# Two transformer layers: windowed attention, then dense latent attention, with gated mixing

A Trainium2 kernel in Tile, and a series of changes to it. Each change is traced through the code, then its result is given.

`phase_a1` normalises and projects the input, `phase_a2` runs windowed attention per 128-token block, and a `Post` pass applies the output projection, gates and residuals; `Latents`, `Gates`, `Dense` and a second `Post` do the same for the second layer. Values are split into an F32R part and its residue, and `mm3` sums three TensorE products of such pairs in PSUM. The SBUF blocks R, Z, X, Y, E and F are large tiles that `at` cuts into byte ranges, and rings hand the same ranges out again and again. Steps are put on a `Plan` with times, and semaphores are derived from the reads and writes in the order in which the code issues them, so that order decides which contents a reader of a reused range sees.

## The inputs

The reference program's inputs, by name, type and shape:

~~~text
x: float32 [1, 2048, 1024]
p: float32 [2, 1, 2048, 256]
norm_g: float32 [2, 1024]
a_w_in: float32 [1, 1024, 2560]
a_sink: float32 [1, 16]
a_w_out: float32 [1, 1024, 1024]
b_w_in: float32 [1, 1024, 1696]
b_q_norm: float32 [1, 384]
b_w_qb: float32 [1, 384, 1536]
b_kv_norm: float32 [1, 256]
b_w_kvb: float32 [1, 256, 2048]
b_w_out: float32 [1, 1024, 1024]
ple_w: float32 [2, 256, 1024]
ple_norm_g: float32 [2, 1024]
ple_w_gate: float32 [2, 1024, 1024]
final_norm_g: float32 [1024]
~~~

## The kernel

This version passes the check below. Parts that the changes do not touch are left out, as marked.

~~~python
import math
import concourse.bass as bass
import concourse.tile as tile
from concourse import mybir
from concourse._compat import with_exitstack
F32 = mybir.dt.float32
F32R = mybir.dt.float32r
AF = mybir.ActivationFunctionType
ALU = mybir.AluOpType
AX = mybir.AxisListType
ET = mybir.EngineType
ENGINES = {ET.PE, ET.Activation, ET.DVE, ET.Pool}
PSUM = bass.MemoryType.PSUM
DRAM = bass.MemoryType.DRAM
P = 128
D = 1024
T = 2048
NT = T // P
NC8 = D // P
TG = 512
NG = T // TG
HEADS = 16
EPS = 1e-6
W3 = 384
SCALE_A = 64 ** -0.5
SCALE_B = 96 ** -0.5
BLOCKS = {"R": (96, F32R), "Z": (32, F32R), "X": (16, F32R), "Y": (16, F32R), "E": (4, F32R), "F": (42.5, F32)}
MAXAT, EXPAT, EXPBY, DENAT_A, TURNAT, TURNBY, PARTAT, MIXAT, FINAT = 0.1, 4.5, 0.75, 0.5, 8.78, 1.33, 0.1, 3, 1.87
PLEAT, PLEBY, RESTAT, RESTBY = 0.6, 8, 0.2, 0.8
STLAG, PSLAG = 1.5, 1.19
US = 1 / 1.3
UNIT = 5.19
PS_X, PS_EV, PS_ST, PS_SS, PS_H, PS_P, PS_HS, PS_SB = 2.17, 0.61, 2.06, 6.29, 1.2, 3, 0.68, 6.5
L_FIRST, L_PACE, L_CUT = -32, 2.6, (9.44, 10.74, 22.24, 26.4, 32.24)
L_US, PS_SL = -0.33, 6.5
A_W1 = ((0, 1), (1, 2), (2, 4), (4, 8))
PREP, PLE_LD = 3, 12
PS_O1 = 8.09
PS_WL, PS_OL, PS_OL2, PS_HL, PS_R1, PS_R2 = 4, 4, 3.72, 3.96, 2.57, 3
L_LD, L_UL, L_KR, L_VS, L_QS, L_NS = 4, 4, 3, 1.8, 1.8, 1.8
G_WL, G_UL, G_R, G_ST = 4.5, 4.5, 3.5, 2.2
D_S, D_S2 = 0.02, 0.05
D_K0, D_KP, D_KM, D_Q, D_R2, D_V = 0.64, 3.7, 9.5, 8, 27, 19
D_LAT, D_RR, D_W = 19, 20, 21
SUMS = (3, 4.2, 5, 7.5, 10.5, 10.7, 13, 14)
G_W, G_U = (-15.79, -9, 2, 8), -9.81
PL_SUM = (4.5, 5.8, 6.6, 8, 9.5, 10.6)
VLAG, GATHAT, ACCAT, DENAT, RECIPAT = 4.3, 1.3, 1.4, 8.4, 13.4
KLAG, RLAG, OLAG, DLAG, ILAG = 1, 0.8, 1, 0.8, 0.6
KAT = (6, 12)
MXAT, LOWAT, EVAT, FOLDAT, ROWAT = 0.25, 0.3, 0.5, 8.4, 9.6
BASE = (1, 0, 0, 0, 0.5)
def pairs(blk, lo, n, step):
    return [((blk, lo + 2 * step * i), (blk, lo + 2 * step * i + step)) for i in range(n)]
SPOTS = (
    {
# ... lines 57 to 60 left out
    {
        "w0": [s for n, kb in (("R", 16), ("R", 40), ("Y", 0), ("Y", 8), ("R", 64), ("R", 72), ("R", 24), ("R", 32)) for s in pairs(n, kb, 1, 4)],
        "w1": pairs("X", 0, 2, 4) + pairs("R", 80, 2, 4),
        "o": (pairs("R", 0, 4, 2) + pairs("R", 48, 4, 2), pairs("Z", 0, 8, 2)),
    },
)
GATES = [45 + 10 * i for i in range(4)] + [(25 + i) * UNIT + 1 for i in range(4)]
E_W, E_O, E_P, E_M = (-16.54, -8.54, -0.54), -44.33, 4.77, ('mix', 'mix', 'mix', 'mix', 'mix', 'mix', 'mix', 'mix')
def early_tables():
    return (
    {
        "w": ([E_W[0], E_W[1], E_W[2], 5, 11, 17, 21, 25], GATES),
        "o": [(E_O + E_P * i, 2.5, i, E_M[i]) for i in range(8)],
        "renew": [(15, (("X", F32R), ("Y", F32R)))],
    },
    {
        "w": ([-4, 1, 5, 9, 13, 17, 21, 25], GATES),
        "o": [(-31 + 3.6 * i, 1.2, i, "dve") for i in range(8)],
        "renew": [(32 * UNIT + 1, (("Z", F32),))],
    },
)
def fv(ap):
    return ap.bitcast(F32)
class Ring:
    def __init__(self, k, *spots):
        self.k, self.spots, self.n = k, spots, 0
    def tile(self, shape, dtype=F32):
        self.n += 1
        return self.k.at(self.spots[(self.n - 1) % len(self.spots)], shape, dtype)
class Banks:
    def __init__(self, k, lo, hi):
        self.k, self.lo, self.hi, self.n = k, lo, hi, lo
    def next(self):
        b = self.n
        self.n = self.lo + (b + 1 - self.lo) % (self.hi - self.lo)
        return self.k.ps[:, b, :]
class Small:
    def __init__(self, k, lo, hi):
        self.k, self.at, self.hi, self.rings = k, lo, hi, {}
    def tile(self, key, n=1):
        if key not in self.rings:
            self.rings[key] = Ring(self.k, *(("F", self.at + i * n / 256) for i in range(4)))
            self.at += n / 64
            assert self.at <= self.hi
        return self.rings[key].tile([P, n])
class Plan:
    def __init__(self, k):
        self.k, self.steps = k, []
    def add(self, t, f, *args):
        self.steps.append((t, f, args))
# ... lines 111 to 114 left out
class K:
    def __init__(self, nc, tc, a, ctx):
        self.nc, self.tc, self.a = nc, tc, a
        self.pool = ctx.enter_context(tc.tile_pool(name="sb", bufs=1, reuse_waits="tile"))
        self.ident = self.pool.tile([P, P], F32, name="ident")
        self.ones = self.pool.tile([P, P], F32R, name="ones")
        self.rcol = self.pool.tile([P, NT], F32, name="rcol")
        self.gam = self.pool.tile([P, 5, NC8], F32, name="gam")
# ... lines 123 to 127 left out
        pp = ctx.enter_context(tc.tile_pool(name="banks", bufs=1, space=PSUM))
        self.ps = pp.tile([P, 8, 512], F32, name="ps")
        self.small = Small(self, 42, 42.5)
        dr = ctx.enter_context(tc.tile_pool(name="scratch", bufs=1, space=DRAM))
        mk = lambda n, s: dr.tile(s, F32, name=n)
# ... lines 133 to 137 left out
        self.a_o = mk("a_o", [D, T])
        self.ple = [mk("ple0", [D, T]), mk("ple1", [D, T])]
        self.h0 = [mk("h00", [D, T]), mk("h01", [D, T])]
        self.h1 = mk("h1", [D, T])
        self.sq = [mk(f"sq{i}", [T]) for i in range(5)]
        self.rs = [mk(f"rs{i}", [T]) for i in range(5)]
        self.b_c = mk("b_c", [2, 2, P, T])
        self.b_kr = mk("b_kr", [2, 32, T])
        self.b_z = mk("b_z", [D, T])
        self.b_q = mk("b_q", [HEADS // 2, 2, P, T])
        self.b_qr = mk("b_qr", [2, 4, P, T])
        self.b_v = mk("b_v", [HEADS, T, 2, 64])
        self.b_o = mk("b_o", [D, T])
        self.a_rden = mk("a_rden", [HEADS, T])
        self.b_den = mk("b_den", [HEADS, T])
        self.b_rden = mk("b_rden", [HEADS, T])
    def block(self, n, dt):
        self.blocks[n] = self.pool.tile([P, int(BLOCKS[n][0] * 256)], dt, name="blk" + n, tag="blk" + n)
    def at(self, spot, shape, dtype=F32):
        n, kb = spot
        lo, size = int(kb * 256), math.prod(shape[1:])
        assert lo + size <= BLOCKS[n][0] * 256, spot
        b = self.blocks[n]
        v = b[0 : shape[0], lo : lo + size]
        if dtype != b.dtype:
            v = v.bitcast(dtype)
        if len(shape) > 2:
            d = " ".join(f"d{i}" for i in range(len(shape) - 1))
            v = v.rearrange(f"p ({d}) -> p {d}", **{f"d{i}": s for i, s in enumerate(shape[1:])})
        return v
    def ring(self, *spots):
        return Ring(self, *spots)
    def fring(self, *kbs):
        return Ring(self, *(("F", kb) for kb in kbs))
    def banks(self, lo, hi):
        return Banks(self, lo, hi)
    def split_sbuf(self, src, hi, lo, pool_lo=True):
        nc = self.nc
        nc.scalar.copy(hi, src)
        eng = nc.gpsimd if pool_lo else nc.vector
        eng.tensor_tensor(out=lo, in0=src, in1=fv(hi), op=ALU.subtract)
    def split_psum(self, src, hi, lo):
        nc = self.nc
        nc.scalar.copy(hi, src)
        nc.vector.tensor_tensor(out=lo, in0=src, in1=fv(hi), op=ALU.subtract)
# ... lines 183 to 186 left out
    def root_start(self, ss, n, key):
        w = ss.shape[1]
        v, r, x = [self.small.tile(c + key, 4 if key == "p" else w)[:, :w] for c in "vrx"]
# ... lines 190 to 193 left out
    def root_table(self, vrx):
        self.nc.scalar.activation(vrx[1], vrx[0], AF.Sqrt)
    def root_end(self, vrx, out=None):
        nc, (v, r, x) = self.nc, vrx
        nc.vector.reciprocal(r, r)
# ... lines 199 to 203 left out
        return out
    def inverse_root(self, ss, n, key, out=None):
        vrx = self.root_start(ss, n, key)
        self.root_table(vrx)
        return self.root_end(vrx, out)
    def sum_split(self, acc):
        n = acc.shape[-1]
        self.acc = self.at(("E", 0), [P, n], F32R), self.at(("E", 2), [P, n], F32R)
        self.split_sbuf(acc, *self.acc, pool_lo=False)
    def sum_mm(self, ps):
        for n, x in enumerate(self.acc):
            self.nc.tensor.matmul(ps, lhsT=self.ones, rhs=x, start=(n == 0), stop=(n == 1))
        return ps
    def sum_out(self, ps, row, i, tg):
        self.nc.scalar.copy(row, ps[0:1, :])
        self.nc.scalar.dma_start(self.sq[i][tg * TG : (tg + 1) * TG].unsqueeze(0), row)
    def root_in(self, i, tg, key):
        ss = self.small.tile("s" + key, 4)
        self.nc.sync.dma_start(ss, self.sq[i][tg * TG : (tg + 1) * TG].rearrange("(t p) -> p t", p=P))
        return ss
    def root_out(self, r, i, tg):
        self.nc.sync.dma_start(self.rs[i][tg * TG : (tg + 1) * TG].rearrange("(t p) -> p t", p=P), r)
    def row_in(self, dst, i, lo, n):
        self.nc.sync.dma_start(dst, self.rs[i][lo : lo + n].unsqueeze(0).broadcast_to([P, n]))
    def mm3(self, out, pairs, first=True, last=True):
        mm = self.nc.tensor.matmul
        n = len(pairs)
        for i, ((lh, ll), (rh, rl)) in enumerate(pairs):
            mm(out, lhsT=lh, rhs=rh, start=(first and i == 0), stop=False)
            mm(out, lhsT=lh, rhs=rl, start=False, stop=False)
            mm(out, lhsT=ll, rhs=rh, start=False, stop=(last and i == n - 1))
    def bcast_load(self, dst, row):
        self.nc.sync.dma_start(dst, row.unsqueeze(0).broadcast_to([P, row.shape[0]]))
def phase_a1(k):
# ... lines 238 to 246 left out
    def pair(tg, j, acc, es=range(2)):
        tok = slice(tg * TG, (tg + 1) * TG)
        xt = xts.tile([P, 2, TG])
        lo, hi = (2 * j + es[0]) * P, (2 * j + es[-1] + 1) * P
        nc.sync.dma_start(xt[:, es[0] : es[-1] + 1], a["c_xT"][lo:hi, tok].rearrange("(c p) t -> p c t", p=P))
        for e in es:
            c = 2 * j + e
            k.split_scaled(xt[:, e], g[:, c : c + 1], uh[tg][:, c], ul[tg][:, c])
            sq = acc if c == 0 else xt[:, e]
            nc.scalar.activation(sq, xt[:, e], AF.Square)
            if c > 0:
                eng = nc.vector if tg == 0 else nc.gpsimd
                eng.tensor_tensor(out=acc, in0=acc, in1=sq, op=ALU.add)
    def norms(tg, acc):
        k.sum_split(acc)
        ps = k.sum_mm(sums.next())
        k.sum_out(ps, rows[tg][0:1], 0, tg)
        cols[tg] = k.inverse_root(k.root_in(0, tg, "p"), D, "p", k.small.tile("ca", 4))
        k.root_out(cols[tg], 0, tg)
        k.row_in(rows[tg], 0, tg * TG, TG)
    def weights(ch, blk, parts=((0, 4), (4, 8)), pool_lo=True):
        wh = k.at((blk, 0), [P, NC8, 256], F32R)
        wl = k.at((blk, 8), [P, NC8, 256], F32R)
        src = w_in[:, ch * 256 : (ch + 1) * 256].rearrange("(c p) n -> p c n", p=P)
        for lo, hi in parts:
            wf = stage.tile([P, 4, 256])[:, : hi - lo]
            nc.sync.dma_start(wf, src[:, lo:hi, :])
            k.split_sbuf(wf, wh[:, lo:hi, :], wl[:, lo:hi, :], pool_lo=(pool_lo or lo > 0))
        return wh, wl
    def product(w, s, tg, ps, cs=range(NC8)):
        wh, wl = w
        sl = slice(s * P, (s + 1) * P)
        k.mm3(ps, [((wh[:, c, sl], wl[:, c, sl]), (uh[tg][:, c, :], ul[tg][:, c, :])) for c in cs], cs[0] == 0, cs[-1] == NC8 - 1)
    def scaled(ps, tg, ring):
        t = ring.tile([P, TG])
        nc.vector.tensor_tensor(out=t, in0=ps, in1=rows[tg], op=ALU.mult)
        return t
    def hilo(ps, tg, dst_hi, dst_lo):
        t, h, l = scaled(ps, tg, ts), ehs.tile([P, TG], F32R), els.tile([P, TG], F32R)
# ... lines 286 to 288 left out
    def keys_out(ps, s, tg):
        row, tok = slice(s * P, (s + 1) * P), slice(tg * TG, (tg + 1) * TG)
        hilo(ps, tg, k.a_kh[row, tok], k.a_kl[row, tok])
    def values(w, t):
        wh, wl = w
        tg, lt = t // 4, slice(t % 4 * P, t % 4 * P + P)
        ps = mps.next()
        k.mm3(ps[:, :256], [((uh[tg][:, c, lt], ul[tg][:, c, lt]), (wh[:, c, :], wl[:, c, :])) for c in range(NC8)])
        vt = ts.tile([P, 4, 2, 64], F32R)
        r = cols[tg][:, t % 4 : t % 4 + 1]
        k.split_scaled(ps[:, :256].rearrange("p (g d) -> p g d", g=4), r, vt[:, :, 0, :], vt[:, :, 1, :])
        nc.scalar.dma_start(k.a_v[t * P : (t + 1) * P], fv(vt))
# ... lines 301 to 310 left out
    acc = accs.tile([P, TG])
    pss = [mps.next() for _ in range(2)]
    nc.scalar.copy(k.small.tile("warm"), fv(k.ones)[:, 0:1])
    pair(0, 0, acc, [0])
    wk = weights(4, "X", A_W1, pool_lo=False)
    pair(0, 0, acc, [1])
    for j in range(4):
        if j > 0:
            pair(0, j, acc)
        for s in range(2):
            product(wk, s, 0, pss[s], range(2 * j, 2 * j + 2))
    norms(0, acc)
    wv = weights(5, "Y")
    nc.sync.dma_start(k.ident, a["c_ident"])
    for tg in range(NG):
        if tg + 1 < NG:
            acc = accs.tile([P, TG])
            for j in range(4):
                pair(tg + 1, j, acc)
        for s in range(2):
            if tg > 0:
                pss[s] = mps.next()
                product(wk, s, tg, pss[s])
            keys_out(pss[s], s, tg)
        for t in range(4 * tg, 4 * tg + 4):
            values(wv, t)
            if t % 4 == 2 and tg + 1 < NG:
                norms(tg + 1, acc)
    for ch in range(4):
        w = weights(ch, "XY"[ch % 2])
        for s in range(2):
            for tg in range(NG):
                queries(w, ch, s, tg)
    for ch in range(3):
# ... lines 345 to 357 left out
    for s in range(2):
        ps = last.next()
        for cs in (range(0, 3), range(3, 6), range(6, 8)):
            rest.append((product, w, s, NG - 1, ps, cs))
        rest.append((gates, ps, 3, s, NG - 1))
    return rest
def phase_a2(k, plan, rest):
    nc, a = k.nc, k.a
    sets = [[k.at((blk, kb), sh, F32R) for kb, sh in zip((0, 8, 16), ([P, 4, 4 * P], [P, 4, 4 * P], [P, 4, 4, P]))]
            for blk in "RZ"]
    qas = k.ring(("R", 64), ("Z", 24))
    pwh, pwl = [k.at(("R", kb), [P, 2, 2, D], F32R) for kb in (24, 40)]
    phls = k.ring(*(("R", kb) for kb in (56, 58, 60, 62)), ("E", 0), ("E", 2))
    pbh, pbl = k.ring(*(("R", 72 + 2 * i) for i in range(6))), k.ring(*(("R", 84 + 2 * i) for i in range(6)))
    bias = {}
    pws, plos, pts, t1s = k.fring(0, 4), k.fring(0, 2, 4, 6), k.fring(8, 10), k.fring(38, 40)
    lgs_ = k.fring(*(18 + 1.5 * ((i + 4) % 13) for i in range(13)))
    rel = k.at(("F", 12), [P, W3])
    rss = k.fring(16, 16.5)
    small = Small(k, 17, 18)
    sink, sink_s = small.tile("sink", HEADS), small.tile("sink_s", HEADS)
    s_ps, t_ps, o_ps, p_ps = k.banks(0, 3), k.banks(3, 5), k.banks(5, 7), k.banks(7, 8)
    def setup():
        nc.sync.dma_start(rel, a["c_rel"])
        k.bcast_load(sink, a["a_sink"][0])
        nc.vector.tensor_scalar_mul(sink_s, sink, 1.0 / SCALE_A)
    def make_bias(blk, heads):
        k.block(blk, F32)
        for i, h in enumerate(heads):
            bias[h] = k.at((blk, 1.5 * i), [P, W3])
            nc.gpsimd.tensor_scalar_mul(bias[h], rel, -(2.0 ** (-8.0 * (h + 1) / HEADS)) / SCALE_A)
    def load_keys(b):
        k0, k1 = max(b - 1, 0), min(b + 3, NT)
        n = k1 - k0
        tok = slice(k0 * P, k1 * P)
        kk, kl, vv = sets[b // 2 % 2]
        for r0 in (0, 64):
            nc.sync.dma_start(fv(kk[r0 : r0 + 64, :, : n * P]), k.a_kh[:, tok].rearrange("(g r) t -> r g t", r=64))
            nc.sync.dma_start(fv(kl[r0 : r0 + 64, :, : n * P]), k.a_kl[:, tok].rearrange("(g r) t -> r g t", r=64))
        nc.sync.dma_start(fv(vv[:, :n]), k.a_v[tok].rearrange("(n p) g s d -> p n g (s d)", p=P))
        return k0, kk, kl, vv
    def ple_weight(i, c):
        pw = pws.tile([P, D])
        nc.sync.dma_start(pw, a["ple_w"][i][c * P : (c + 1) * P, :])
        k.split_sbuf(pw, pwh[:, i, c, :], pwl[:, i, c, :])
    pst = {}
    def ple_load(i, tg):
        for c in range(2):
            pt = pts.tile([P, TG])
            nc.sync.dma_start(pt, a["c_pT"][i][c * P : (c + 1) * P, tg * TG : (tg + 1) * TG])
            pst[i, tg, c] = pt
    def ple_split(i, tg, c):
        pt = pst[i, tg, c]
        ph, pl = phls.tile([P, TG], F32R), phls.tile([P, TG], F32R)
        k.split_sbuf(pt, ph, pl)
        pst[i, tg, c] = (ph, pl)
    def ple_block(i, tg, f, ring):
# ... lines 415 to 417 left out
        ot = plos.tile([P, TG])
        nc.scalar.copy(ot, ps)
        pst["o"] = ot
    def ple_store(i, tg, f):
        nc.sync.dma_start(k.ple[i][f * P : (f + 1) * P, tg * TG : (tg + 1) * TG], pst["o"])
    bst = {}
    def prep(b):
# ... lines 425 to 432 left out
        qa = qas.tile([P, HEADS, P], F32R)
# ... lines 434 to 436 left out
        bst[b] = (qa, small.tile("rd", HEADS), kk, kl, vv, k0 - base, nk, c0, w, keys)
    groups = [(b, g) for b in range(NT) for g in range(4)]
    gst = {}
    def score(n, j):
        b, g = groups[n]
        qa, rdb, kk, kl, vv, kb, nk, c0, w, keys = bst[b]
        h = 4 * g + j
        sp = s_ps.next()
        nc.tensor.matmul(sp[:, :w], lhsT=qa[:, h, :], rhs=kk[:, g, keys], start=True, stop=False)
        nc.tensor.matmul(sp[:, :w], lhsT=qa[:, h, :], rhs=kl[:, g, keys], start=False, stop=True)
        gst[n, "s", j] = sp
    def maxes(n, j):
        b, g = groups[n]
        c0, w = bst[b][7:9]
        if j == 0:
            gst[n] = ([], small.tile("mx", 4))
        lgs, mx = gst[n]
        h = 4 * g + j
        sp = gst.pop((n, "s", j))
        lg = lgs_.tile([P, W3])
        nc.vector.tensor_tensor_reduce(
            out=lg[:, :w], in0=sp[:, :w], in1=bias[h][:, c0 : c0 + w], scale=1.0,
            scalar=sink_s[:, h : h + 1], op0=ALU.add, op1=ALU.max, accum_out=mx[:, j : j + 1],
        )
        lgs.append(lg)
        if j == 3:
            nm, es = small.tile("nm", 4), small.tile("es", 4)
            nc.vector.tensor_scalar_mul(nm, mx, -SCALE_A)
            nc.vector.tensor_tensor(out=es, in0=sink[:, 4 * g : 4 * g + 4], in1=nm, op=ALU.add)
            gst[n] = (lgs, nm, es, small.tile("den", 4))
# ... lines 467 to 481 left out
    def turn(n, i):
# ... lines 483 to 486 left out
        gst[n, i] = (tp, pbh.tile([P, 512], F32R), pbl.tile([P, 512], F32R))
    def part(n, i):
        k.split_psum(*gst[n, i])
# ... lines 490 to 499 left out
    def finish(n):
# ... lines 501 to 503 left out
        t1 = t1s.tile([64, 512])
# ... lines 505 to 507 left out
        if g == 3:
            rp = t_ps.next()
            nc.tensor.transpose(rp[:HEADS, :P], rdb, k.ident)
            rs = rss.tile([HEADS, P])
# ... lines 512 to 559 left out
class Post:
    def __init__(self, k, layer, spots, o_dram, rden, z_dram, w_out, resid, out, early):
        self.k, self.layer, self.final = k, layer, layer == 1
        self.o_dram, self.rden, self.z_dram, self.resid, self.out = o_dram, rden, z_dram, resid, out
        self.srcs = (w_out, k.a["ple_w_gate"][layer])
        w0, w1, self.ospots = spots["w0"], spots["w1"], spots["o"]
        self.wspots = w0, w1 + w0[:4]
        halves = [((blk, kb), (blk, kb + 2)) for spot in w0[4:] for blk, kb in spot]
        self.hspots = self.ospots[0], halves
        self.stages = k.fring(*((4,) * early + (0, 4) * 8))
        two, rows, baccs = ((36, 38, 40), (30, 32), (28, 34)) if self.final else ((30, 32, 34), (36, 38), (28, 40))
        self.ins = [[("F", kb) for kb in kbs] for kbs in ((8, 10, 12), two, two if self.final else (0, 2, 14))]
        self.xrs, self.sqs, self.faccs, self.baccs = k.fring(18, 20, 22), k.fring(26), k.fring(24, 14), k.fring(*baccs)
        self.lasts = k.fring(4, 6)
        self.rows, self.gts, self.plts = k.fring(*rows), k.fring(18, 20, 22), k.fring(26, 14)
        self.spare = ("F", baccs[1])
        first = [("F", kb) for kb in (8, 10, 12, *two, 24, 16)]
        if self.final:
            self.hfs = first + [("Z", 2 * i) for i in range(16)] + first
        else:
# ... lines 580 to 584 left out
        self.gate_g = k.gam[:, 2 + layer]
    def renew(self, *blocks):
        for n, dt in blocks:
            self.k.block(n, dt)
    def w_load(self, n, f):
        wf = self.stages.tile([P, NC8, P])
        self.k.nc.sync.dma_start(wf, self.srcs[n][:, f * P : (f + 1) * P].rearrange("(c p) n -> p c n", p=P))
        self.st["w", n, f] = wf
    def w_split(self, n, f):
        k = self.k
        hi, lo = [k.at(s, [P, NC8, P], F32R) for s in self.wspots[n][f]]
        k.split_sbuf(self.st.pop(("w", n, f)), hi, lo, pool_lo=False)
        self.w[n][f] = (hi, lo)
    def o_load(self, tg, c):
        k, nc = self.k, self.k.nc
        tok = slice(tg * TG, (tg + 1) * TG)
        of, rt, zt = [k.at(s, [P, TG]) for s in self.ins[0 if c % 2 == 0 else 2 if tg == 0 else 1]]
        nc.sync.dma_start(of, self.o_dram[c * P : (c + 1) * P, tok])
        for i in range(2):
            nc.sync.dma_start(rt[64 * i : 64 * i + 64], self.rden[2 * c + i : 2 * c + i + 1, tok].broadcast_to([64, TG]))
        nc.sync.dma_start(zt, self.z_dram[c * P : (c + 1) * P, tok])
        self.st["of", tg, c] = of, rt, zt
    def o_gate(self, tg, c, how):
        nc = self.k.nc
        of, rt, zt = self.st["of", tg, c]
        one, two = {"pool": (nc.gpsimd, nc.gpsimd), "mix": (nc.gpsimd, nc.gpsimd), "dve": (nc.vector, nc.vector), "both": (nc.gpsimd, nc.vector)}[how]
        one.tensor_tensor(out=rt, in0=rt, in1=zt, op=ALU.mult)
        two.tensor_tensor(out=of, in0=of, in1=rt, op=ALU.mult)
    def o_cut(self, tg, c, how):
        k, nc = self.k, self.k.nc
        of = self.st.pop(("of", tg, c))[0]
        hi, lo = [k.at(s, [P, TG], F32R) for s in self.ospots[tg % 2][c]]
        if how == "pool":
            nc.gpsimd.tensor_copy(hi, of)
            nc.gpsimd.tensor_tensor(out=lo, in0=of, in1=fv(hi), op=ALU.subtract)
        else:
            k.split_sbuf(of, hi, lo, pool_lo=(how == "mix"))
        self.st["o", tg, c] = hi, lo
    def product(self, n, f, src, cols=TG, bank=False):
        hi, lo = self.w[n][f]
        ps = (self.sums if bank else self.mps).next()[:, :cols]
        self.k.mm3(ps, [((hi[:, c], lo[:, c]), src(c)) for c in range(NC8)])
        return ps
    def x_load(self, tg, f):
        xr = self.xrs.tile([P, TG])
        self.k.nc.sync.dma_start(xr, self.resid[f * P : (f + 1) * P, tg * TG : (tg + 1) * TG])
        self.st["x", tg, f] = xr
    def front(self, tg, f):
        self.st["f", tg, f] = self.product(0, f, lambda c: self.st["o", tg, c], bank=(tg == f == 0))
    def add(self, tg, f):
        xr = self.st["x", tg, f]
        self.k.nc.vector.tensor_tensor(out=xr, in0=self.st.pop(("f", tg, f)), in1=xr, op=ALU.add)
    def x_square(self, tg, f):
        self.square(1, tg, f, self.st["x", tg, f], self.faccs, self.sqs)
# ... lines 639 to 642 left out
    def square(self, i, g, f, x, accs, sqs):
        n = x.shape[-1]
        if f == 0:
            self.st["acc", i, g] = accs.tile([P, n])
        sq = self.st["acc", i, g] if f == 0 else sqs.tile([P, n])
        self.k.nc.scalar.activation(sq, x, AF.Square)
        self.st["sq", i, g, f] = sq
    def gather(self, i, g, f, eng="gpsimd"):
        acc, sq = self.st["acc", i, g], self.st.pop(("sq", i, g, f))
        if f > 0:
            getattr(self.k.nc, eng).tensor_tensor(out=acc, in0=acc, in1=sq, op=ALU.add)
    def sum_split(self, i, g):
        self.k.sum_split(self.st.pop(("acc", i, g)))
    def sum_mm(self, i, g):
        bank = self.sums.next()
        self.st["s"] = self.k.sum_mm(bank[:, : self.k.acc[0].shape[-1]])
    def sum_copy(self, i, g):
        n = self.st["s"].shape[-1]
        row = self.k.at(self.spare, [1, n]) if i == 1 else self.gts.tile([1, n])
        self.k.nc.scalar.copy(row, self.st["s"][0:1, :])
        self.st["sr"] = row
    def slot(self, i):
        return i + 2 * self.layer
    def span(self, i, g):
        lo, n = (g * TG, TG) if i == 1 else self.segs[g]
        return slice(lo, lo + n)
    def sum_out(self, i, g):
        self.k.nc.sync.dma_start(self.k.sq[self.slot(i)][self.span(i, g)].unsqueeze(0), self.st["sr"])
    def root_in(self, i, g):
        src = self.k.sq[self.slot(i)][self.span(i, g)].rearrange("(t p) -> p t", p=P)
        sp = self.span(i, g)
        ss = self.k.small.tile("sp", 4)[:, : (sp.stop - sp.start) // P]
        self.k.nc.sync.dma_start(ss, src)
        self.st["ss"] = ss
    def root(self, i, g, step):
# ... lines 678 to 681 left out
        else:
            out = self.k.rcol[:, 4 * g : 4 * g + 4] if i == 2 and not self.final else None
            self.st["r"] = self.k.root_end(self.st["root"], out)
    def root_out(self, i, g):
        dst = self.k.rs[self.slot(i)][self.span(i, g)].rearrange("(t p) -> p t", p=P)
        self.k.nc.sync.dma_start(dst, self.st["r"])
    def row_in(self, i, g):
        sp = self.span(i, g)
        row = (self.rows if i == 1 else self.lasts).tile([P, sp.stop - sp.start])
        self.k.row_in(row, self.slot(i), sp.start, sp.stop - sp.start)
        self.st["row", i, g] = row
# ... lines 693 to 705 left out
    def p_load(self, g, f):
        sp = self.span(2, g)
        pt = self.plts.tile([P, sp.stop - sp.start])
# ... lines 709 to 716 left out
    def mixin(self, g, f, step):
# ... lines 718 to 720 left out
        if step == 0:
            ps = self.st.pop(("b", g, f))
            gt = self.st["g", g, f] = self.gts.tile([P, ps.shape[-1]])
# ... lines 724 to 735 left out
    def h_store(self, g, f):
        self.k.nc.sync.dma_start(self.out[f * P : (f + 1) * P, self.span(2, g)], self.hv(g, f))
# ... lines 738 to 742 left out
    def turn(self, g, step):
# ... lines 744 to 748 left out
        elif step == 1:
            ps = self.st["s"]
            n = ps.shape[-1] // P
            ss, junk = k.small.tile("sp", 4)[:, :n], self.gts.tile([P, P])
# ... lines 753 to 769 left out
        else:
            row = self.lasts.tile([P, self.st["rowp"].shape[-1]])
# ... lines 772 to 787 left out
    def warm_root(self):
        k = self.k
        x = k.small.tile("sp", 4)[:, 0:1]
        k.nc.scalar.activation(x, k.ident[:, 0:1], AF.Sqrt)
    def sums_at(self, add, t, i, g):
        add(t, self.sum_split, i, g)
        steps = (
            (self.sum_mm,), (self.sum_copy,), (self.sum_out,), (self.root_in,),
            (self.root, 0), (self.root, 1), (self.root, 2), (self.root_out,),
        )
        for dt, (f, *args) in zip(SUMS, steps):
            add(t + dt, f, i, g, *args)
    def schedule(self, plan, base, tables):
        add = lambda t, f, *args: plan.add(base + t * US, f, *args)
        for t, f, args in tables:
            add(t, getattr(self, f), *args)
        for tg in range(NG):
            for f in range(NC8):
                t = (NC8 * tg + f) * UNIT
                te = t + UNIT + PS_EV
                add(t, self.front, tg, f)
                add(te - PS_X, self.x_load, tg, f)
                add(te, self.add, tg, f)
                add(te + 0.9, self.x_square, tg, f)
                add(te + 1.6, self.gather, 1, tg, f)
                add(te + PS_ST, self.x_store, tg, f)
                if tg > 0:
                    to = NC8 * (tg - 1) * UNIT + (PS_O1 + 3.4 * f if tg == 1 else 4.7 * f + 4)
                    add(to - PS_OL2, self.o_load, tg, f)
                    add(to, self.o_gate, tg, f, "both")
                    add(to + 1.9, self.o_cut, tg, f, "both")
            self.sums_at(add, NC8 * (tg + 1) * UNIT + PS_SS, 1, tg)
        t = NG * NC8 * UNIT
        for tg in range(NG):
            tb = t + NC8 * tg * UNIT
            add(tb - (PS_R1 if tg < NG - 1 else PS_R2), self.row_in, 1, tg)
            for f in range(NC8):
                th = tb - NC8 * UNIT + (0.5 + 0.8 * f if tg == 0 else 1.2 + 0.75 * f) * UNIT + PS_H
                add(th - PS_HL, self.h_load, tg, f)
                add(th, self.h_cut, tg, f)
# ... lines 828 to 873 left out
class Latents:
    NW = 672
# ... lines 876 to 888 left out
    def load(self, key, src):
        wf = self.stage.tile([P, D])
# ... lines 891 to 893 left out
    def w_load(self, c):
        self.load(c, self.k.a["b_w_in"][0][c * P : (c + 1) * P, 0 : self.NW])
# ... lines 896 to 899 left out
    def u_load(self, t):
        k = self.k
        xt = (self.stage if t < 2 else self.xts).tile([P, NC8, P])
        k.nc.sync.dma_start(xt, k.h1[:, t * P : (t + 1) * P].rearrange("(c p) t -> p c t", p=P))
        self.st["u", t] = xt
    def u_split(self, t):
        self.us[t] = self.uhs.tile([P, NC8, P], F32R), self.uls.tile([P, NC8, P], F32R)
# ... lines 907 to 917 left out
    def rope_weights(self):
        self.rw = [self.k.at(("Y", kb), [P, 3, 512], F32R) for kb in (0, 6)]
# ... lines 920 to 932 left out
    def down_out(self, t, hf):
        if hf == 0:
            self.st["cf", t] = self.cfs.tile([P, self.NW])
        cf = self.st["cf", t][:, hf * 336 : (hf + 1) * 336]
        self.k.nc.scalar.activation(cf, self.st.pop(("d", t, hf)), AF.Copy, scale=self.k.rcol[:, t : t + 1])
    def squares(self, t):
        nc, cf = self.k.nc, self.st["cf", t]
        cn = self.st["cn", t] = self.cns.tile([P, self.NW])
        ss = self.st["ss"] = self.k.small.tile("sn", 2)
# ... lines 942 to 955 left out
    def key_rope(self, t):
# ... lines 957 to 959 left out
        t1, t2 = self.t1s.tile([P, 16]), self.t2s.tile([P, 16])
# ... lines 961 to 977 left out
    def turn_out(self, t):
# ... lines 979 to 981 left out
        if t % 2 == 0:
            self.st["kr"] = self.kr.tile([32, 2, 2 * P], F32R)
# ... lines 984 to 990 left out
    def values(self, t, hf):
        lt, sl = slice(t % 4 * P, t % 4 * P + P), slice(hf * 512, (hf + 1) * 512)
        ps = self.mps.next()
        self.k.mm3(ps, [((self.ch[:, 3 + c, lt], self.cl[:, 3 + c, lt]), [w[:, c, sl] for w in self.vw]) for c in range(2)])
        self.st["v", t, hf] = ps
    def values_out(self, t, hf):
        vt = self.vts.tile([P, 8, 2, 64], F32R)
# ... lines 998 to 1007 left out
    def query_rope(self, t, step):
        nc = self.k.nc
        if step == 0:
            qr, tm = [r.tile([P, HEADS, 2, 16]) for r in (self.qrs, self.tms)]
# ... lines 1012 to 1031 left out
    def query_out(self, t):
        rh, rl = self.rhs.tile([P, 512], F32R), self.rls.tile([P, 512], F32R)
# ... lines 1034 to 1039 left out
    def latent_store(self, tg):
        for s, x in enumerate((self.ch, self.cl)):
            dst = self.k.b_c[s][:, :, tg * TG : (tg + 1) * TG].rearrange("c p t -> p c t")
            self.k.nc.sync.dma_start(dst, fv(x[:, 3:5, :]))
    def nope(self, tg, hp):
        sl = slice(hp * P, (hp + 1) * P)
        ps = self.mps.next()
        self.k.mm3(ps, [([w[:, c, sl] for w in self.qw], (self.ch[:, c, :], self.cl[:, c, :])) for c in range(3)])
        self.st["n", hp] = ps
    def nope_out(self, tg, hp):
        e = self.ehs.tile([P, TG], F32R), self.els.tile([P, TG], F32R)
        self.k.split_psum(self.st["n", hp], *e)
        self.st["n", hp] = e
    def nope_store(self, tg, hp):
        for s, e in enumerate(self.st["n", hp]):
            dst = self.k.b_q[hp, s, :, tg * TG : (tg + 1) * TG]
            self.k.nc.sync.dma_start(dst, fv(e))
    def schedule(self, plan, base):
        now = [0.0]
        def add(t, f, *args):
            plan.add(base + t * US, f, *args)
        def pe(dur, f, *args):
            add(now[0], f, *args)
            now[0] += dur
# ... lines 1064 to 1123 left out
class Gates:
    GT = 256
# ... lines 1126 to 1133 left out
    def w_load(self, j, half):
        wf = self.stage.tile([P, 4, 256])
# ... lines 1136 to 1146 left out
    def u_load(self, tg, half):
        xt = self.xts.tile([P, 4, self.GT])
# ... lines 1149 to 1151 left out
    def u_split(self, tg, half):
        if half == 0:
            self.st["u", tg] = [r.tile([P, NC8, self.GT], F32R) for r in (self.uhs, self.uls)]
        s = slice(4 * half, 4 * half + 4)
        self.k.split_sbuf(self.st.pop(("x", tg, half)), *[u[:, s] for u in self.st["u", tg]], pool_lo=(half == 0))
    def row(self, tg):
        row = self.st["r", tg] = self.rows.tile([P, self.GT])
        self.k.row_in(row, 2, tg * self.GT, self.GT)
    def product(self, tg, j, e, q=0, n=1):
        if e == q == 0:
            self.st["z", tg, j] = self.mps.next()
        uh, ul = self.st["u", tg]
        sl = slice(e * P, (e + 1) * P)
        self.k.mm3(
            self.st["z", tg, j][:, e * self.GT : (e + 1) * self.GT],
            [([w[:, c, sl] for w in self.w[j]], (uh[:, c, :], ul[:, c, :])) for c in range(q * NC8 // n, (q + 1) * NC8 // n)],
            q == 0, q == n - 1,
        )
    def scale(self, tg, j):
        zt, ps = self.zts.tile([P, 2, self.GT]), self.st["z", tg, j]
# ... lines 1172 to 1182 left out
    def tail(self, dense, add, t):
# ... lines 1184 to 1204 left out
        return t
    def drain(self, add, te, tg, j, scale=0.3, silu=1.2):
        add(te + scale, self.scale, tg, j)
        add(te + silu, self.silu, tg, j)
        add(te + G_ST, self.store, tg, j)
    def schedule(self, plan, base, dense):
        add = lambda t, f, *args: plan.add(base + t * US, f, *args)
        for j in range(4):
            for half in range(2):
                t = G_W[j] + 2.8 * half
                add(t - G_WL, self.w_load, j, half)
                add(t, self.w_split, j, half)
        for tg in range(T // self.GT):
            t0 = 4 * tg * UNIT
            for half in range(2):
                t = t0 + G_U + 2.8 * half
                add(t - G_UL, self.u_load, tg, half)
                add(t, self.u_split, tg, half)
            add(t0 - G_R, self.row, tg)
            for j in range(4):
                if tg == T // self.GT - 1:
                    continue
                for e in range(2):
                    add(t0 + (j + e / 2) * UNIT, self.product, tg, j, e)
                self.drain(add, t0 + (j + 1) * UNIT, tg, j)
        for t, f, *args in dense.start():
            add(t, f, *args)
        return base + self.tail(dense, add, 28 * UNIT) * US
class Dense:
    def __init__(self, k):
        self.k = k
        self.phs, self.pls = k.ring(*(("X", 2 * i) for i in range(8))), k.ring(*(("R", 80 + 2 * i) for i in range(8)))
        self.qs = k.ring(*(("Z", kb) for kb in (16, 20, 24)))
        self.stages = k.fring(12)
        self.es = k.fring(36, 12)
        self.small, self.mts = Small(k, 34, 36), k.fring(16, 16.5)
        self.pes = k.fring(18, 20, 22, 24, 26)
        self.ots, self.drs = k.fring(28, 30), k.fring(32)
        self.s_ps, self.a_ps, self.o_ps, self.m_ps = k.banks(0, 3), k.banks(3, 4), k.banks(4, 6), k.banks(6, 8)
        self.units = [(h, g) for h in range(HEADS) for g in range(NG)]
        self.keys, self.kh, self.kl, self.vt = [None] * 3, [None] * 3, [None] * 3, [None] * 2
        self.state, self.acts = {}, {}
    def latents(self):
        k, nc = self.k, self.k.nc
        at = lambda n, kb, sh: k.at((n, kb), sh, F32R)
        self.ch, self.cl = at("R", 0, [P, 2, T]), at("R", 48, [P, 2, T])
        self.wh, self.wl = at("R", 16, [P, 2, D]), at("R", 40, [P, 2, D])
        for s, ct in ((0, self.ch), (1, self.cl)):
            nc.sync.dma_start(fv(ct), k.b_c[s].rearrange("c p t -> p c t"))
    def w_load(self, i):
        c, n = i // 2, i % 2
        wf = self.stages.tile([P, 512])
# ... lines 1257 to 1261 left out
    def rope_rows(self, i):
# ... lines 1263 to 1267 left out
        nc.gpsimd.memset(fv(self.kh[i][96:97, :]), 1.0)
    def k_mm(self, hp, tg):
        sl, tok = slice(hp * P, (hp + 1) * P), slice(tg * TG, (tg + 1) * TG)
        ps = self.m_ps.next()
# ... lines 1272 to 1274 left out
    def k_cut(self, hp, tg):
        e = self.es.tile([P, 2, TG], F32R)
        self.k.split_psum(self.state["k", hp, tg], e[:, 0], e[:, 1])
        self.state["k", hp, tg] = e
    def place_k(self, hp, tg):
        nc = self.k.nc
        tok = slice(tg * TG, (tg + 1) * TG)
# ... lines 1282 to 1290 left out
    def load_q(self, u):
        k, nc = self.k, self.k.nc
        h, g = self.units[u]
        tok = slice(g * TG, (g + 1) * TG)
        q = self.qs.tile([97, 2, TG], F32R)
        qh, ql = q[:, 0], q[0:96, 1]
        r0 = 32 * (h % 4)
        n0 = 64 * (h % 2)
        nc.sync.dma_start(fv(q[0:64]), k.b_q[h // 2][:, n0 : n0 + 64, tok].rearrange("s r t -> r s t"))
        nc.sync.dma_start(fv(q[64:96]), k.b_qr[:, h // 4, r0 : r0 + 32, tok].rearrange("s r t -> r s t"))
        self.state[u] = (qh, ql, self.small.tile("mm", 16).rearrange("p (a b) -> p a b", a=4))
    def max_step(self, u, s):
        nc = self.k.nc
        h, g = self.units[u]
        qh, ql, mm = self.state[u]
        qt, kc = s // 4, s % 4
        ps = self.m_ps.next()
        nc.tensor.matmul(
            ps, lhsT=qh[0:96, qt * P : (qt + 1) * P], rhs=self.kh[h % 3][0:96, kc * TG : (kc + 1) * TG],
            start=True, stop=True,
        )
        nc.vector.tensor_reduce(out=mm[:, qt, kc : kc + 1], in_=ps, axis=AX.X, op=ALU.max)
    def max_fold(self, u):
        qh, ql, mm = self.state[u]
        m = self.small.tile("m", 4)
        self.k.nc.vector.tensor_reduce(out=m, in_=mm, axis=AX.X, op=ALU.max)
        self.state[u] = (qh, ql, m)
    def max_row(self, u):
# ... lines 1319 to 1322 left out
        mt = self.mts.tile([4, P], F32R)
        nc.scalar.mul(mt, ps[0:4, 0:P], -1.0)
        self.state["m", u] = mt
    def place_row(self, u):
        self.k.nc.sync.dma_start(fv(self.state[u][0][96:97, :]), fv(self.state.pop(("m", u))))
    def scores(self, u, kt):
# ... lines 1329 to 1337 left out
        ph, pl, pe = self.phs.tile([P, TG], F32R), self.pls.tile([P, TG], F32R), self.pes.tile([P, TG])
        nc.scalar.activation(pe, sp, AF.Exp, scale=SCALE_B)
        nc.scalar.copy(ph, pe)
        self.acts.setdefault(u, {})[kt] = (pe, ph, pl)
    def lows(self, u, kt):
        nc = self.k.nc
        st = self.acts[u]
        pe, ph, pl = st[kt]
        nc.gpsimd.tensor_tensor(out=pl, in0=pe, in1=fv(ph), op=ALU.subtract)
    def gather(self, u, kt):
        nc = self.k.nc
        st = self.acts[u]
        if kt == 1:
            st["acc"] = self.a_ps.next()
        if kt > 0:
            prev = st[0][0] if kt == 1 else st["acc"]
            nc.vector.tensor_tensor(out=st["acc"], in0=prev, in1=st[kt][0], op=ALU.add)
    def values(self, u, kt):
        nc = self.k.nc
        h, g = self.units[u]
        st = self.acts[u]
        if kt == 0:
            st["o"] = self.o_ps.next()
        _, ph, pl = st[kt]
        v = self.vt[h % 2][:, kt, :]
        nc.tensor.matmul(st["o"], lhsT=v, rhs=ph, start=(kt == 0), stop=False)
        nc.tensor.matmul(st["o"], lhsT=v, rhs=pl, start=False, stop=(kt == NT - 1))
    def evacuate(self, u):
# ... lines 1366 to 1368 left out
        t = self.ots.tile([64, TG])
# ... lines 1370 to 1375 left out
        k.nc.sync.dma_start(k.b_o[64 * h : 64 * h + 64, g * TG : (g + 1) * TG], self.state.pop(("o", u)))
    def split_acc(self, u):
        self.ah, self.al = [self.k.at(("E", kb), [P, TG], F32R) for kb in (0, 2)]
        self.k.split_psum(self.acts[u]["acc"], self.ah, self.al)
    def density(self, u):
        k, nc = self.k, self.k.nc
        h, g = self.units[u]
        self.acts.pop(u)
        ps = self.m_ps.next()
        for n, x in enumerate((self.ah, self.al)):
            nc.tensor.matmul(ps, lhsT=k.ones, rhs=x, start=(n == 0), stop=(n == 1))
        dr = self.drs.tile([1, TG])
        nc.scalar.copy(dr, ps[0:1, :])
        self.state["d", u] = dr
    def spread(self, u):
        k, nc = self.k, self.k.nc
        h, g = self.units[u]
        tok = slice(g * TG, (g + 1) * TG)
        nc.sync.dma_start(k.b_den[h : h + 1, tok], self.state["d", u])
        dd = self.small.tile("dd", 16)[0:32, :]
        nc.sync.dma_start(dd, k.b_den[h, tok].rearrange("(p f) -> p f", p=32))
        self.state["d", u] = dd
# ... lines 1398 to 1415 left out
    def schedule(self, plan, base):
        nu = len(self.units)
        for u, (h, g) in enumerate(self.units):
            t0 = base + NT * u
            if u + 2 < nu:
                plan.add(t0, self.load_q, u + 2)
            if h + 1 < HEADS and g == 1:
                plan.add(t0, self.load_v, h + 1)
            for kt in range(NT):
                t = t0 + kt
                plan.add(t, self.scores, u, kt)
                v, s = (u + 1, kt + 8) if kt < 8 else (u + 2, kt - 8)
                if v < nu:
                    plan.add(t + MXAT, self.max_step, v, s)
                plan.add(t + LOWAT, self.lows, u, kt)
                plan.add(t + GATHAT, self.gather, u, kt)
                plan.add(t + VLAG, self.values, u, kt)
            plan.add(t0 + NT - 1 + VLAG + EVAT, self.evacuate, u)
            plan.add(t0 + NT - 1 + VLAG + EVAT + OLAG, self.store, u)
            plan.add(t0 + NT + ACCAT, self.split_acc, u)
            plan.add(t0 + NT + DENAT, self.density, u)
            plan.add(t0 + NT + DENAT + DLAG, self.spread, u)
            plan.add(t0 + NT + RECIPAT, self.recip, u)
            plan.add(t0 + NT + RECIPAT + ILAG, self.store_recip, u)
            if h % 2 == 1 and h + 1 < HEADS and g < 2:
                for i in range(2):
                    plan.add(t0 + KAT[i] + 0.5, self.k_mm, (h + 1) // 2, 2 * g + i)
                    plan.add(t0 + KAT[i] + 0.55, self.k_cut, (h + 1) // 2, 2 * g + i)
                    plan.add(t0 + KAT[i] + 0.5 + KLAG, self.place_k, (h + 1) // 2, 2 * g + i)
            if u + 1 < nu:
                plan.add(t0 + FOLDAT, self.max_fold, u + 1)
                plan.add(t0 + ROWAT, self.max_row, u + 1)
                plan.add(t0 + ROWAT + RLAG, self.place_row, u + 1)
        return base + NT * nu
# ... lines 1450 to 1485 left out
def kernel(**inputs):
# ... lines 1487 to 1492 left out
    for n, v in arr.items():
        arrays[f"in_{n}"] = v
        aps[n] = nc.dram_tensor(f"in_{n}", v.shape, mybir.dt.from_np(v.dtype), kind="ExternalInput").ap()
    out = nc.dram_tensor("out_0", (D, T), F32, kind="ExternalOutput").ap()
# ... lines 1497 to 1501 left out
~~~

## The check

Each version is built for the chip and then run in the instruction-level simulator with its race detector on. The run must end, and the outputs must be finite and agree with the reference within bounds. A version can fail by a data race (a PSUM bank conflict among them), a semaphore race, a deadlock, NaN or inf, wrong values, a read of memory that it has not written, or a refusal by the build. The simulator fills memory that was never written with NaN and refuses most reads of bytes that still belong to an earlier tile. Tile gives a tile its slot at its first write; tiles of one tag take their slots in the order in which the code first writes them, while other ready work may be reordered; a deadlock over slots is found when the kernel is built.

## Change 1, to the kernel above

This one passes the check and is taken as given; some later changes start from it.

~~~diff
--- before.py
+++ after.py
@@ -35,7 +35,7 @@
 L_US, PS_SL = -0.33, 6.5
 A_W1 = ((0, 1), (1, 2), (2, 4), (4, 8))
 PREP, PLE_LD = 3, 12
-PS_O1 = 8.09
+PS_O1 = 15.5
 PS_WL, PS_OL, PS_OL2, PS_HL, PS_R1, PS_R2 = 4, 4, 3.72, 3.96, 2.57, 3
 L_LD, L_UL, L_KR, L_VS, L_QS, L_NS = 4, 4, 3, 1.8, 1.8, 1.8
 G_WL, G_UL, G_R, G_ST = 4.5, 4.5, 3.5, 2.2
@@ -64,14 +64,14 @@
         "o": (pairs("R", 0, 4, 2) + pairs("R", 48, 4, 2), pairs("Z", 0, 8, 2)),
     },
 )
-GATES = [45 + 10 * i for i in range(4)] + [(25 + i) * UNIT + 1 for i in range(4)]
+GATES = [45, 55, 65, 126] + [(25 + i) * UNIT + 1 for i in range(4)]
 E_W, E_O, E_P, E_M = (-16.54, -8.54, -0.54), -44.33, 4.77, ('mix', 'mix', 'mix', 'mix', 'mix', 'mix', 'mix', 'mix')
 def early_tables():
     return (
     {
         "w": ([E_W[0], E_W[1], E_W[2], 5, 11, 17, 21, 25], GATES),
         "o": [(E_O + E_P * i, 2.5, i, E_M[i]) for i in range(8)],
-        "renew": [(15, (("X", F32R), ("Y", F32R)))],
+        "renew": [(0.2, (("X", F32R), ("Y", F32R)))],
     },
     {
         "w": ([-4, 1, 5, 9, 13, 17, 21, 25], GATES),
@@ -568,7 +568,10 @@
         self.hspots = self.ospots[0], halves
         self.stages = k.fring(*((4,) * early + (0, 4) * 8))
         two, rows, baccs = ((36, 38, 40), (30, 32), (28, 34)) if self.final else ((30, 32, 34), (36, 38), (28, 40))
-        self.ins = [[("F", kb) for kb in kbs] for kbs in ((8, 10, 12), two, two if self.final else (0, 2, 14))]
+        self.ins = [[("F", kb) for kb in kbs] for kbs in ((8, 10, 12), two if self.final else (0, 2, 14))]
+        self.duos = [[("F", kb) for kb in kbs] for kbs in ((8, 10), (12, two[0]), two[1:])]
+        self.rdens = k.ring(*(("R", kb) for kb in (88, 90)) if self.final else (("Y", kb) for kb in (8, 10)))
+        self.selspot = ("R", 92) if self.final else ("Y", 12)
         self.xrs, self.sqs, self.faccs, self.baccs = k.fring(18, 20, 22), k.fring(26), k.fring(24, 14), k.fring(*baccs)
         self.lasts = k.fring(4, 6)
         self.rows, self.gts, self.plts = k.fring(*rows), k.fring(18, 20, 22), k.fring(26, 14)
@@ -598,15 +601,50 @@
     def o_load(self, tg, c):
         k, nc = self.k, self.k.nc
         tok = slice(tg * TG, (tg + 1) * TG)
-        of, rt, zt = [k.at(s, [P, TG]) for s in self.ins[0 if c % 2 == 0 else 2 if tg == 0 else 1]]
+        if tg > 0:
+            of, zt = [k.at(s, [P, TG]) for s in self.duos[(8 * (tg - 1) + c) % 3]]
+            rt = None
+        else:
+            of, rt, zt = [k.at(s, [P, TG]) for s in self.ins[c % 2]]
         nc.sync.dma_start(of, self.o_dram[c * P : (c + 1) * P, tok])
-        for i in range(2):
+        for i in range(2 if tg == 0 else 0):
             nc.sync.dma_start(rt[64 * i : 64 * i + 64], self.rden[2 * c + i : 2 * c + i + 1, tok].broadcast_to([64, TG]))
         nc.sync.dma_start(zt, self.z_dram[c * P : (c + 1) * P, tok])
         self.st["of", tg, c] = of, rt, zt
+    def spread_init(self):
+        k, nc = self.k, self.k.nc
+        one = lambda lo: k.ident[:, lo : lo + HEADS].unsqueeze(2).broadcast_to([P, HEADS, 64])
+        self.sel = k.at(self.selspot, [P, HEADS, 64], F32R)
+        nc.gpsimd.tensor_tensor(out=self.sel, in0=one(0), in1=one(32), op=ALU.add)
+        for _ in range(2):
+            nc.gpsimd.memset(fv(self.rdens.tile([P, TG], F32R)), 0.0)
+    def spread_load(self, tg):
+        k, nc = self.k, self.k.nc
+        tmp = k.at(("F", 14 if tg == 1 else 16), [P, TG])
+        for p in (0, 32):
+            nc.sync.dma_start(tmp[p : p + HEADS], self.rden[:, tg * TG : (tg + 1) * TG])
+        self.st["tmp"] = tmp
+    def spread_cut(self, tg):
+        nc = self.k.nc
+        tmp, rd = self.st["tmp"], self.rdens.tile([P, TG], F32R)
+        for p in (0, 32):
+            nc.scalar.copy(rd[p : p + HEADS], tmp[p : p + HEADS])
+        lo = slice(32, 32 + HEADS)
+        nc.vector.tensor_tensor(out=rd[lo], in0=tmp[lo], in1=fv(rd[lo]), op=ALU.subtract)
+        self.st["rd", tg] = rd
+    def o_spread(self, tg, c):
+        of, _, zt = self.st["of", tg, c]
+        ps = self.mps.next()
+        heads = self.sel[:, 2 * c : 2 * c + 2].rearrange("p a b -> p (a b)")
+        self.k.nc.tensor.matmul(ps, lhsT=heads, rhs=self.st["rd", tg], start=True, stop=True)
+        self.st["of", tg, c] = of, ps, zt
     def o_gate(self, tg, c, how):
         nc = self.k.nc
         of, rt, zt = self.st["of", tg, c]
+        if tg > 0:
+            nc.vector.tensor_tensor(out=zt, in0=rt, in1=zt, op=ALU.mult)
+            nc.gpsimd.tensor_tensor(out=of, in0=of, in1=zt, op=ALU.mult)
+            return
         one, two = {"pool": (nc.gpsimd, nc.gpsimd), "mix": (nc.gpsimd, nc.gpsimd), "dve": (nc.vector, nc.vector), "both": (nc.gpsimd, nc.vector)}[how]
         one.tensor_tensor(out=rt, in0=rt, in1=zt, op=ALU.mult)
         two.tensor_tensor(out=of, in0=of, in1=rt, op=ALU.mult)
@@ -801,6 +839,7 @@
         add = lambda t, f, *args: plan.add(base + t * US, f, *args)
         for t, f, args in tables:
             add(t, getattr(self, f), *args)
+        add(5 if self.final else 0.3, self.spread_init)
         for tg in range(NG):
             for f in range(NC8):
                 t = (NC8 * tg + f) * UNIT
@@ -812,10 +851,14 @@
                 add(te + 1.6, self.gather, 1, tg, f)
                 add(te + PS_ST, self.x_store, tg, f)
                 if tg > 0:
-                    to = NC8 * (tg - 1) * UNIT + (PS_O1 + 3.4 * f if tg == 1 else 4.7 * f + 4)
-                    add(to - PS_OL2, self.o_load, tg, f)
+                    to = NC8 * (tg - 1) * UNIT + (PS_O1 + 3.2 * f if tg == 1 else 4.7 * f + 4)
+                    add(to - PS_OL2 - (4.2 if tg > 1 else 3.3), self.o_load, tg, f)
+                    add(to - 0.6, self.o_spread, tg, f)
                     add(to, self.o_gate, tg, f, "both")
                     add(to + 1.9, self.o_cut, tg, f, "both")
+                    if f == 0:
+                        add(to - 7, self.spread_load, tg)
+                        add(to - 2, self.spread_cut, tg)
             self.sums_at(add, NC8 * (tg + 1) * UNIT + PS_SS, 1, tg)
         t = NG * NC8 * UNIT
         for tg in range(NG):
~~~

## Change 2, on top of change 1

~~~diff
--- before.py
+++ after.py
@@ -260,10 +260,18 @@
     def norms(tg, acc):
         k.sum_split(acc)
         ps = k.sum_mm(sums.next())
-        k.sum_out(ps, rows[tg][0:1], 0, tg)
-        cols[tg] = k.inverse_root(k.root_in(0, tg, "p"), D, "p", k.small.tile("ca", 4))
-        k.root_out(cols[tg], 0, tg)
-        k.row_in(rows[tg], 0, tg * TG, TG)
+        ss, junk = k.small.tile("sp", 4), rows[tg][:, 0:P]
+        for i in range(4):
+            nc.vector.tensor_tensor_reduce(
+                out=junk, in0=ps[:, i * P : (i + 1) * P], in1=k.ident, scale=1.0, scalar=0.0,
+                op0=ALU.mult, op1=ALU.add, accum_out=ss[:, i : i + 1],
+            )
+        cols[tg] = k.inverse_root(ss, D, "p", k.small.tile("ca", 4))
+    def spread(tg):
+        ps = sums.next()
+        for i in range(4):
+            nc.tensor.transpose(ps[:, i * P : (i + 1) * P], cols[tg][:, i : i + 1].broadcast_to([P, P]), k.ident)
+        nc.scalar.copy(rows[tg], ps)
     def weights(ch, blk, parts=((0, 4), (4, 8)), pool_lo=True):
         wh = k.at((blk, 0), [P, NC8, 256], F32R)
         wl = k.at((blk, 8), [P, NC8, 256], F32R)
@@ -319,9 +327,10 @@
             pair(0, j, acc)
         for s in range(2):
             product(wk, s, 0, pss[s], range(2 * j, 2 * j + 2))
+    nc.sync.dma_start(k.ident, a["c_ident"])
     norms(0, acc)
     wv = weights(5, "Y")
-    nc.sync.dma_start(k.ident, a["c_ident"])
+    spread(0)
     for tg in range(NG):
         if tg + 1 < NG:
             acc = accs.tile([P, TG])
@@ -331,10 +340,12 @@
             if tg > 0:
                 pss[s] = mps.next()
                 product(wk, s, tg, pss[s])
+                if s == 0:
+                    spread(tg)
             keys_out(pss[s], s, tg)
         for t in range(4 * tg, 4 * tg + 4):
             values(wv, t)
-            if t % 4 == 2 and tg + 1 < NG:
+            if t % 4 == 3 and tg + 1 < NG:
                 norms(tg + 1, acc)
     for ch in range(4):
         w = weights(ch, "XY"[ch % 2])
~~~

The change keeps the norm factors of `phase_a1` on chip, taking columns from `ps` through `k.ident` and rebuilding `rows[tg]` with transposes in a new `spread`. Two things are to be checked: whether `spread(tg)` overwrites the `junk` in `rows[tg]` before any reader of that row, and whether `ps` stays intact and `k.ident` is loaded when the reductions in `norms` read them.

`norms(tg, acc)` sends four reductions through `junk`, columns 0 to 127 of `rows[tg]`. `spread(tg)` then fills four 128-column pieces of a bank and copies all 512 columns into `rows[tg]`. For tg = 0 it is issued before the loop; for tg > 0 it follows `product(wk, s, tg, pss[s])` at s = 0. Both stand ahead of `keys_out(pss[s], s, tg)`, where `scaled` reads the row. `norms(tg + 1, acc)` at t % 4 == 3 touches the next group's row only. Each transpose of a broadcast column puts factor n in column n of every partition, so the row is whole before use.

The `ones` matmul leaves each token's sum on all 128 partitions of `ps`. Multiplying by `k.ident` and adding along the row picks `ps[p, i * P + p]`, the (t p) layout that `root_in` had. The next `sums.next()` is in `spread`, whose transposes need `cols[tg]`, hence all four reductions. The load of `k.ident` is now issued before `norms(0, acc)`, so the reductions wait for that DMA. `"sp"` was already `root_in`'s key, so `Small` does not grow.

Verdict: it passes the check.

Result: the version passed the check.

## Change 3, to the kernel above

~~~diff
--- before.py
+++ after.py
@@ -600,8 +600,7 @@
         tok = slice(tg * TG, (tg + 1) * TG)
         of, rt, zt = [k.at(s, [P, TG]) for s in self.ins[0 if c % 2 == 0 else 2 if tg == 0 else 1]]
         nc.sync.dma_start(of, self.o_dram[c * P : (c + 1) * P, tok])
-        for i in range(2):
-            nc.sync.dma_start(rt[64 * i : 64 * i + 64], self.rden[2 * c + i : 2 * c + i + 1, tok].broadcast_to([64, TG]))
+        nc.sync.dma_start(rt, self.rden[2 * c : 2 * c + 2, tok].unsqueeze(1).broadcast_to([2, 64, TG]))
         nc.sync.dma_start(zt, self.z_dram[c * P : (c + 1) * P, tok])
         self.st["of", tg, c] = of, rt, zt
     def o_gate(self, tg, c, how):
~~~

The change replaces the two 64-partition broadcast loads of `rden` in `o_load` with one DMA from a [2, 64, TG] view. Two things are to be checked: whether that view fills `rt` with head `2 * c` on partitions 0 to 63 and head `2 * c + 1` on 64 to 127, and whether the load stays ordered after the `rden` stores and before `o_gate`.

`self.rden[2 * c : 2 * c + 2, tok]` is [2, TG]; `.unsqueeze(1).broadcast_to([2, 64, TG])` repeats row 2c 64 times and then row 2c + 1 64 times. In element order, view row 64a + r meets partition 64a + r of `rt`, so partitions 0 to 63 hold head 2c and 64 to 127 hold head 2c + 1. The SBUF side is a plain [P, TG] tile, and the Trainium skill's DMA page allows a repeating source. By that page's rule the slowest dims 128 and 2 give two engines, 64 rows each, far below 65,535 descriptors.

The one DMA reads the same two rows and 512 columns as the pair did, from the same `rden` tile, at the same planned time. In `Dense` the last `store_recip` is planned at t0 + 16 + 13.4 + 0.6, 14 past the returned end; `o_load` for tg = 3 begins (83.04 + 4 - 3.72) / 1.3 = 64 past the base of `Post`. `o_gate` follows each load, by 3.72 of `Post`'s units for tg > 0, and reads `rt` on all 128 partitions, so it waits for the DMA's full count. Contents and order hold.

Verdict: it passes the check.

Result: the version passed the check.

## Change 4, on top of change 1

~~~diff
--- before.py
+++ after.py
@@ -839,7 +839,7 @@
         add = lambda t, f, *args: plan.add(base + t * US, f, *args)
         for t, f, args in tables:
             add(t, getattr(self, f), *args)
-        add(5 if self.final else 0.3, self.spread_init)
+        add(0.3, self.spread_init)
         for tg in range(NG):
             for f in range(NC8):
                 t = (NC8 * tg + f) * UNIT
~~~

The change schedules `spread_init` at 0.3 in both layers, where the final layer had it at 5. Two things are to be checked: whether `Dense.values` has read every last `pls` tile in R 88 to 96 before `spread_init` writes `sel` and `rdens` there, and whether nothing else writes those bytes between the earlier `spread_init` and the last `o_spread`.

`self.pls` has eight 2 KiB slots from R 80, and 16 steps a unit make slot = kt % 8. The last unit, head 15 with g = 3, thus leaves kt = 12, 13, 14, 15 in R 88, 90, 92, 94. `values` reads step kt at t0 + kt + 4.3. Against the end `base + NT * nu` that `Dense.schedule` returns, t0 is -16, so these reads are issued at 0.3, 1.3, 2.3 and 3.3. With that end plus `BASE[4]` = 0.5 as the base of the final `Post`, `add(0.3, self.spread_init)` falls at 0.5 + 0.3 / 1.3 = 0.73, ahead of the last three.

`spread_init` zeroes R 88 to 92 and writes the zeros and ones of `sel` into R 92 to 96. The waits follow issue order within one block, so for kt = 13, 14 and 15 the writes come after `lows` and before `values`. The matmul for kt = 13 loses its residue; those for 14 and 15 add whole value rows with weight one, while the denominator, summed from `pe`, does not change.

Later the bytes are safe: the gate weight on R 88 and R 92 is split at 126, after the last `o_spread` at 119.34. Head 15 is wrong for tokens 1536 to 2047.

Verdict: it gives wrong values.

Result: the version gave wrong values.

~~~text
output 0 (1, 2048, 1024): relative error 2.184e-01 (under 2e-2 is asked for); farthest at (0, 1841, 738): 1.3139100074768066 for -1.80429208278656
~~~

## Change 5, on top of change 1

~~~diff
--- before.py
+++ after.py
@@ -839,7 +839,7 @@
         add = lambda t, f, *args: plan.add(base + t * US, f, *args)
         for t, f, args in tables:
             add(t, getattr(self, f), *args)
-        add(5 if self.final else 0.3, self.spread_init)
+        add(7.1, self.spread_init)
         for tg in range(NG):
             for f in range(NC8):
                 t = (NC8 * tg + f) * UNIT
@@ -851,8 +851,8 @@
                 add(te + 1.6, self.gather, 1, tg, f)
                 add(te + PS_ST, self.x_store, tg, f)
                 if tg > 0:
-                    to = NC8 * (tg - 1) * UNIT + (PS_O1 + 3.2 * f if tg == 1 else 4.7 * f + 4)
-                    add(to - PS_OL2 - (4.2 if tg > 1 else 3.3), self.o_load, tg, f)
+                    to = NC8 * (tg - 1) * UNIT + (PS_O1 + 3.4 * f if tg == 1 else 4.7 * f + 4)
+                    add(to - PS_OL2 - 4.2, self.o_load, tg, f)
                     add(to - 0.6, self.o_spread, tg, f)
                     add(to, self.o_gate, tg, f, "both")
                     add(to + 1.9, self.o_cut, tg, f, "both")
~~~

The change schedules `spread_init` at 7.1 in both layers, widens the first-group gating step from 3.2 to 3.4, and uses one lead for every later `o_load`. Two things are to be checked: whether each `duos` pair is reloaded only after `o_cut` has read its earlier contents, and whether `spread_init` has prepared `sel` and `rdens` before `spread_cut` and `o_spread` use them.

`duos` has three pairs, picked by `(8 * (tg - 1) + c) % 3`, so a pair returns three chunks later. For tg = 1, `to` is 15.5 + 3.4f; `o_cut` is at to + 1.9 and `o_load` at to - 7.92. The reload is at to + 10.2 - 7.92 = to + 2.28, after the cut. Later groups step by 4.7 and reload at to + 6.18. At the seam, the loads for tg = 2 come at 37.6, 42.3 and 47.0, while their pairs were cut at 34.4, 37.8 and 41.2. The last cut, 41.2, also precedes `front` of tg = 1 at 8 * 5.19 = 41.52.

`spread_init` at 7.1 writes `sel` and zeroes both `rdens` slots. `spread_load` of tg = 1 follows at 8.5, `spread_cut` at 13.5, `o_spread` at 14.9. The two tiles taken in `spread_init` bring the ring back to slot 0, and the cut rewrites rows 0 to 15 and 32 to 47, leaving zeros elsewhere. In the final layer 7.1 / 1.3 = 5.46 lies past the last `Dense.values`, 3.3 after the Dense end. Everything is prepared before use.

Verdict: it passes the check.

Result: the version passed the check.
